# A change to a kernel

A Trainium2 kernel in raw Bass. Each change is traced through the code before it is run; then its result is given, and at the end why.

## The inputs

From the reference program:

~~~python
D_MODEL = 1024
BATCH = 1
SEQ = 128
DEPTH = 2
DEC_BATCH = 1
DEC_SEQ = 256
PAST_LEN = 128
GRID_W = 64
A_HEADS = 4
A_DH = 64
A_DV = 128
B_HEADS = 8
B_DH = 64
NA_ROWS = 8
NA_COLS = 16
C_HEADS = 4
C_DK = 64
C_DV = 128
RET_CHUNK = 128
N_BRANCH = 3
N_EXPERTS = 16
EXPERT_FF = 1024
EC_FACTOR = 2
ROPE_BASE = 10000.0
EPS = 1e-6
Q_BLOCK = 128
NEG_INF = -1e30
A_QK = A_HEADS * 2 * A_DH
A_V = A_HEADS * A_DV
B_W = B_HEADS * B_DH
C_QK = C_HEADS * C_DK
C_V = C_HEADS * C_DV
D_IN = 2 * A_QK + A_V + 3 * B_W + 2 * C_QK + 2 * C_V + N_BRANCH * D_MODEL
kernel_name = 'hybrid_diffusion_trunk_step'
~~~

The reference program's inputs, by name, type and shape:

~~~text
x_prompt: float32 [1, 128, 1024]
x_sample: float32 [1, 256, 1024]
cache_a_k: float32 [1, 2, 128, 4, 2, 64]
cache_a_v: float32 [1, 2, 128, 4, 128]
cache_b_k: float32 [1, 2, 128, 8, 64]
cache_b_v: float32 [1, 2, 128, 8, 64]
state_c_fwd: float32 [1, 2, 4, 64, 128]
state_c_bwd: float32 [1, 2, 4, 64, 128]
c: float32 [1, 1024]
c_ctx: float32 [1024]
w_mod: float32 [2, 1024, 6144]
b_mod: float32 [2, 6144]
norm_mix: float32 [2, 1024]
norm_ffn: float32 [2, 1024]
w_in: float32 [2, 1024, 7680]
diff_lambda: float32 [2, 4, 64]
diff_norm: float32 [2, 512]
na_rpb: float32 [2, 8, 15, 31]
ret_decay: float32 [2, 2, 4]
ret_norm: float32 [2, 512]
w_proj_a: float32 [2, 512, 1024]
w_proj_b: float32 [2, 512, 1024]
w_proj_c: float32 [2, 512, 1024]
w_out: float32 [2, 1024, 1024]
w_router: float32 [2, 1024, 16]
w_exp_gate: float32 [2, 16, 1024, 1024]
w_exp_up: float32 [2, 16, 1024, 1024]
w_exp_down: float32 [2, 16, 1024, 1024]
norm_final: float32 [1024]
~~~

## The kernel

This version passes the check below. Parts that the changes do not touch are left out, as marked.

~~~python
import math
from contextlib import ExitStack
import numpy as np
import concourse.bass as bass
from concourse import mybir
F32 = mybir.dt.float32
ALU = mybir.AluOpType
ACT = mybir.ActivationFunctionType
AX_X = mybir.AxisListType.X
P = 128
D = 1024
KD = D // P
NBLK = 3
T = NBLK * P
CTX = slice(0, P)
LAT = slice(P, T)
DEPTH = 2
GRID_W = 64
HEADS_A = 4
HEADS_B = 8
HEADS_C = 4
RPB_ROWS, RPB_COLS = 15, 31
NE = 16
CAP_CTX = 2 * P // NE
CAP_LAT = 2 * (T - P) // NE
SLOTS = CAP_CTX + CAP_LAT
HALF = P // 2
EPS = 1e-6
SCALE = 64 ** -0.5
NEG = -1e30
SLAB = 512
RING = 4
DENSE_SLABS = 32
EXPERT_SLABS = 6
MOD_AHEAD = 4
DVE_MODULATES = ((0, 2, 3, 5, 6), (2, 4, 7))
CONST_AT = {}
# ... lines 38 to 44 left out
CONST_COLS = _at
def shape_constants():
    t = np.zeros((P, CONST_COLS), np.float32)
    def put(name, value):
        a, b = CONST_AT[name]
        t[:, a:b] = value
# ... lines 51 to 80 left out
    put("gather_experts", np.tile(np.eye(32)[:, 0:NE], (4, 1)))
# ... lines 82 to 91 left out
def build(nc, x_rows, cvec, cache_k, cache_v, state_f, state_b, w_mod, layer_vectors, layer_scalars,
          w_in, rpb_rev, w_pa, w_pb, w_pc, w_out, w_router, w_gate, w_up, w_down, norm_final, const_in,
          y_out, new_ak, new_av, new_bk, new_bv, new_sf, new_sb):
    ctx = ExitStack()
    sems = []
    def sb(name, shape):
        return ctx.enter_context(nc.sbuf_tensor(name, shape, F32))
    def sem(name):
        s = ctx.enter_context(nc.semaphore(name))
        sems.append(s)
        return s
    with ctx:
        ring = sb("ring", [P, RING, KD, SLAB])
        xT = sb("xT", [P, KD, T])
        hT = sb("hT", [P, KD, T])
        const = sb("const", [P, CONST_COLS])
        dense = sb("dense", [P, 13824])
        silu_c = sb("silu_c", [P, KD, 32])
        modT = sb("modT", [P, 48, 2])
        scale_mix = sb("scale_mix", [P, KD, 2])
        scale_ffn = sb("scale_ffn", [P, KD, 2])
        vec_rows = sb("vec_rows", [72, P])
        vecT = sb("vecT", [P, 72])
        square = sb("square", [P, 2, T])
        rs = sb("rs", [P, T])
        tmp = sb("tmp", [P, 2, T])
        wide = sb("wide", [P, 2, KD, SLAB])
        wide_cols = wide[:].rearrange("p u k n -> p (u k n)")
        merged = wide_cols[:, 0:KD * T].rearrange("p (k t) -> p k t", k=KD)
        bias0 = wide_cols[:, KD * T:KD * T + 2048].rearrange("p (r c) -> p r c", c=GRID_W)
        probs = wide_cols[:, KD * T + 2048:KD * T + 2048 + 4 * T].rearrange("p (a b t) -> p a b t", a=2, b=2)
        probsT = wide_cols[:, KD * T + 2048 + 4 * T:KD * T + 2048 + 8 * T].rearrange("p (a b t) -> p a b t", a=2, b=2)
        assert KD * T + 2048 + 8 * T == 2 * KD * SLAB
        akcT = sb("akcT", [P, 4, P])
        bkcT = sb("bkcT", [P, 4, P])
        small = sb("small", [P, 2, 8])
        layer_rows = sb("layer_rows", [P, 4 * 64 + 8 + 2])
        lam_rows = layer_rows[:, 0:256].rearrange("p (a d) -> p a d", a=4)
        decay = layer_rows[:, 256:264]
        layer_c = layer_rows[:, 264:266]
        lamb = sb("lamb", [P, 8])
        gain_a = sb("gain_a", [P, 4])
# ... lines 134 to 143 left out
        def c_(name):
            a, b = CONST_AT[name]
            return const[:, a:b]
# ... lines 147 to 149 left out
        AQ, AK, BQ, BK, CQ, CK, CG = 0, 4, 8, 12, 16, 18, 20
# ... lines 151 to 173 left out
        def carve(n):
            nonlocal at
            at += n
            return dense[:, at - n:at]
# ... lines 178 to 194 left out
        psum = ctx.enter_context(nc.psum_tensor("psum", [P, 8, SLAB], F32))
        Z = [0, 1]
        S = [2, 3]
        TR = [4, 7]
        O = [5, 6]
        slab_in = [sem(f"slab_in{i}") for i in range(EXPERT_SLABS)]
        mod_in = [ctx.enter_context(nc.semaphore(f"mod_in{i}")) for i in range(MOD_AHEAD)]
        router_in = sem("router_in")
        rows_in = sem("rows_in")
        small_in = sem("small_in")
# ... lines 205 to 216 left out
        c_ready = sem("c_ready")
        c_zero = sem("c_zero")
        vec_tr = sem("vec_tr")
        vec_ready = sem("vec_ready")
# ... lines 221 to 321 left out
        V, A_, G, M = nc.vector, nc.scalar, nc.gpsimd, nc.tensor
        def chain(eng, s):
            n = 0
            def then(ins):
                nonlocal n
                n += 1
                ins.then_inc(s, 1)
                eng.wait_ge(s, n)
            return then
        def clear_all(used):
            with nc.Block() as block:
                @block.sync
                def _(sp):
                    for s in used[0::5]:
                        sp.sem_clear(s)
                @block.tensor
                def _(pe):
                    for s in used[1::5]:
                        pe.sem_clear(s)
                @block.vector
                def _(dve):
                    for s in used[2::5]:
                        dve.sem_clear(s)
                @block.scalar
                def _(sc):
                    for s in used[3::5]:
                        sc.sem_clear(s)
                @block.gpsimd
                def _(pool):
                    for s in used[4::5]:
                        pool.sem_clear(s)
        def mod_ahead(sp, of_layer, j):
            sp.dma_start(ring[:, j], w_mod[of_layer].rearrange("(k p) n -> p k n", p=P)[:, :, j * SLAB:(j + 1) * SLAB]
                         ).then_inc(mod_in[j], 16)
        def sum_squares(dve, first):
            dve.wait_ge(sq_ready, first + 2)
            V.tensor_tensor(sum_sq, square[:, 0, :], square[:, 1, :], ALU.add).then_inc(sq_used, 2)
            for k in range(2, KD):
                dve.wait_ge(sq_used, first + k)
                dve.wait_ge(sq_ready, first + k + 1)
                V.tensor_tensor(sum_sq, sum_sq, square[:, k % 2, :], ALU.add).then_inc(sq_used, 1)
        def transpose(out, in_):
            n = in_.shape[0]
            return M.matmul(out, in_, ident[0:n, 0:n], start=True, stop=True, is_transpose=True)
        x_in = hT[:].rearrange("p k t -> p (k t)").rearrange("p (b d) -> p b d", b=NBLK)
        with nc.Block() as block:
            @block.sync
            def _(sp):
                sp.dma_start(vec_rows[0:2 * KD, :], cvec.rearrange("g (k p) -> (g k) p", p=P)).then_inc(rows_in, 16)
                sp.dma_start(const[:], const_in).then_inc(rows_in, 16)
                sp.dma_start(x_in, x_rows.rearrange("(b p) d -> p b d", p=P)).then_inc(rows_in, 16)
                for j in range(MOD_AHEAD):
                    mod_ahead(sp, 0, j)
            @block.tensor
            def _(pe):
                pe.wait_ge(rows_in, 48)
                for k in range(KD):
                    if k >= 4:
                        pe.wait_ge(x_ev, k - 3)
                    for b in range(NBLK):
                        last = transpose(psum[:, k % 4, b * P:(b + 1) * P], x_in[:, b, k * P:(k + 1) * P])
                    last.then_inc(x_tr, 1)
                transpose(psum[:, 4, 0:2 * KD], vec_rows[0:2 * KD, :]).then_inc(vec_tr, 1)
            @block.vector
            def _(dve):
                for k in range(KD):
                    dve.wait_ge(x_tr, k + 1)
                    V.tensor_copy(xT[:, k, :], psum[:, k % 4, 0:T]).then_inc(x_ev, 1)
            @block.gpsimd
            def _(pool):
                G.memset(silu_c[:], 0.0).then_inc(c_zero, 1)
                G.memset(w_r[:], 0.0)
            @block.scalar
            def _(sc):
                sc.wait_ge(vec_tr, 1)
                sc.wait_ge(c_zero, 1)
                A_.activation(silu_c[:, :, 0:2].rearrange("p k g -> p g k"),
                              psum[:, 4, 0:2 * KD].rearrange("p (g k) -> p g k", g=2), ACT.Silu).then_inc(c_ready, 1)
        clear_all([rows_in, x_tr, x_ev, vec_tr, c_zero, c_ready])
        with nc.Fori(0, DEPTH) as layer:
            with nc.Block() as block:
                START_FILL = [("mod", 0), ("mod", 1), ("modT", 0), ("mod", 2), ("modT", 1), ("mod", 3), ("modT", 2), ("modT", 3)]
                Z_FIRST = 11
                A_FILL = [[("z", Z_FIRST + t)] for t in range(14)]
                B_FILL = ([[("norm", t), ("z", 25 + t)] for t in range(4)] + [[("z", 25 + t)] for t in range(4, 8)]
                          + [[("mod", 4), ("mod", 5)], [("modT", 4), ("mod", 6), ("modT", 5)], [("mod", 7), ("modT", 6), ("mod", 8)],
                             [("modT", 7), ("mod", 9), ("modT", 8)], [("mod", 10), ("modT", 9), ("mod", 11)], [("modT", 10), ("modT", 11)]])
                FILL = START_FILL + [("z", g) for g in range(Z_FIRST)] + [x for step in A_FILL + B_FILL for x in step]
                FILLERS = len(FILL)
                def f_of(kind, i):
                    return FILL.index((kind, i))
                def mod_rows(j):
                    if j < 4:
                        return probsT.rearrange("p a b t -> p (a b t)")[:, (j % 2) * SLAB:(j % 2 + 1) * SLAB]
                    return (square, tmp)[j % 2][:].rearrange("p u t -> p (u t)")[:, 0:SLAB]
                parts_start = probsT.rearrange("p a b t -> p (a b t)")[:, 2 * SLAB:2 * SLAB + P]
                def mod_parts(j):
                    return parts_start[:, 32 * j:32 * j + 32] if j < 4 else rs[:, 32 * (j - 4):32 * (j - 3)]
                Z_GROUPS = ([(0, j, "T") for j in range(4)] + [(1, j, "T") for j in range(4)]
                            + [(2, j, "rows") for j in range(NBLK)]
                            + [(3, j, "T") for j in range(4)] + [(4, j, "T") for j in range(4)]
                            + [(5, j, "rows") for j in range(NBLK)]
                            + [(6, j, "T") for j in range(4)] + [(7, j, "rows") for j in range(NBLK)]
                            + [(8, j, "T") for j in range(4)])
                SCATTER_ORDER = [4 * (q // 2) + 2 * half + q % 2 for q in range(4) for half in range(2)]
                UNITS = 12
                A_STEPS = UNITS + 2
                SLABS = ([("mod", j) for j in range(MOD_AHEAD)] + [("w_in", j) for j in range(9)] + [("mod", j) for j in range(4, 12)]
                         + [x for b in range(3) for x in (("w_in", 9 + 2 * b), ("branch", b), ("w_in", 10 + 2 * b))] + [("w_out", 0), ("w_out", 1)])
                assert len(SLABS) == DENSE_SLABS
                def slab_source(n):
                    kind, j = SLABS[n]
                    w = [w_pa, w_pb, w_pc][j] if kind == "branch" else {"mod": w_mod, "w_in": w_in, "w_out": w_out}[kind]
                    rows = w[layer].rearrange("(k p) n -> p k n", p=P)
                    return rows if kind == "branch" else rows[:, :, j * SLAB:(j + 1) * SLAB]
                def slab_into(n):
                    if SLABS[n][0] == "branch":
                        return ring[:, n % RING].rearrange("p k n -> p (k n)").rearrange("p (k n) -> p k n", k=4)
                    return ring[:, n % RING]
                def expert_slab(s):
                    return ring[:, s] if s < RING else wide[:, s - RING]
                def chunk_ready_wait(eng, mixer, k):
                    by_dve = DVE_MODULATES[mixer]
                    if k in by_dve:
                        eng.wait_ge(h_dve, (len(DVE_MODULATES[0]) if mixer else 0) + by_dve.index(k) + 1)
                    else:
                        eng.wait_ge(h_act, (KD - len(DVE_MODULATES[0]) if mixer else 0) + sum(c not in by_dve for c in range(k)) + 1)
                def wait_slab_free(eng, n):
                    kind, j = SLABS[n]
                    if kind == "mod":
                        eng.wait_ge(z_full, f_of("mod", j) + 1)
                    elif kind == "w_in" and j < 9:
                        last_group = max(g for g, (slab, _, _) in enumerate(Z_GROUPS) if slab == j)
# ... lines 455 to 462 left out
                def _(sp):
                    sp.dma_start(vec_rows[:], layer_vectors[layer]).then_inc(small_in, 16)
                    sp.dma_start(layer_rows[:], bass.AP(layer_scalars.tensor, layer_scalars.offset + layer * 266, [[0, P], [1, 266]])).then_inc(small_in, 16)
                    sp.dma_start(kc_rows, cache_k[layer]).then_inc(keys_in, 16)
                    for n in range(MOD_AHEAD, DENSE_SLABS):
                        wait_slab_free(sp, n - RING)
                        sp.dma_start(slab_into(n), slab_source(n)).then_inc(slab_in[n % RING], 16)
                        if n == MOD_AHEAD + 2:
                            sp.dma_start(vc_rows, cache_v[layer]).then_inc(values_in, 16)
                            sp.dma_start(w_r[:, :, 0:NE], w_router[layer].rearrange("(k p) e -> p k e", p=P)).then_inc(router_in, 16)
                            for d, src in enumerate((state_f, state_b)):
                                sp.dma_start(state0[:, d], src[layer].rearrange("(c i) k e -> (i k) c e", c=2)).then_inc(state_in, 16)
                            for b in range(2):
                                for half in range(2):
                                    q_row = 2 * b + half
                                    skew = bass.AP(rpb_rev.tensor,
                                                   rpb_rev.offset + layer * (HEADS_B * RPB_ROWS * RPB_COLS) + ((7 - q_row) * HEADS_B * RPB_COLS + 15 - (GRID_W - 1)),
                                                   [[1, GRID_W], [RPB_COLS, 4 * HEADS_B], [1, GRID_W]])
                                    sp.dma_start(bias[b][GRID_W * half:GRID_W * (half + 1)], skew).then_inc(bias_in, 16)
                    def load(expert, s):
                        w = (w_gate, w_up, w_down)[s // 2]
                        sp.dma_start(expert_slab(s), w[layer, expert].rearrange("(k p) n -> p k n", p=P)[:, :, (s % 2) * SLAB:(s % 2 + 1) * SLAB]
                                     ).then_inc(slab_in[s], 16)
                    def wait_used(expert, s):
                        sp.wait_ge((gate_h, up_h, down_full)[s // 2], expert * 2 + (s % 2 + 1))
                    for s in (0, 1, 5, 2, 3, 4):
                        if s < RING:
                            wait_slab_free(sp, DENSE_SLABS - RING + s)
                        elif s == 5:
                            sp.wait_ge(br_read, 3 * KD)
                        else:
                            sp.wait_ge(w_full, KD)
                            sp.wait_ge(stored, 32)
                        load(0, s)
                    with sp.Fori(0, NE - 1) as expert:
                        for s in range(EXPERT_SLABS):
                            wait_used(expert, s)
                            load(expert + 1, s)
                    for j in range(MOD_AHEAD):
                        wait_used(NE - 1, j)
                        mod_ahead(sp, DEPTH - 1 - layer, j)
                @block.gpsimd
                def _(pool):
                    link = chain(pool, pool_link)
                    pool.wait_ge(decay_exp, 1)
                    four = [P, 4, P]
                    link(G.tensor_tensor(in_decay[:], in_decay[:], c_("is_below").unsqueeze(1).to_broadcast(four), ALU.mult))
                    link(G.tensor_tensor(bwd_decay[:], bwd_decay[:], c_("is_above").unsqueeze(1).to_broadcast(four), ALU.mult))
                    G.tensor_tensor(in_decay[:], in_decay[:], bwd_decay[:], ALU.add).then_inc(in_decay_ready, 1)
                    pool.wait_ge(bias_in, 64)
                    for b in bias:
                        G.tensor_tensor(b, b, c_("window").unsqueeze(1).to_broadcast([P, 32, GRID_W]), ALU.add).then_inc(bias_ready, 1)
                    pool.wait_ge(cg_exp, 1)
                    G.tensor_scalar(cg_sig, cg_sig, 1.0, None, ALU.add).then_inc(cg_one, 1)
                    pool.wait_ge(br_full, 3 * KD)
                    G.memset(acc, 0.0).then_inc(acc_zero, 1)
                @block.tensor
                def _(pe):
                    def slab_here(n):
                        pe.wait_ge(slab_in[n % RING], 16 * (n // RING))
                    def bank_free(f):
                        if f >= 2:
                            pe.wait_ge(z_read, f - 1)
                        return Z[f % 2]
                    def norm_sum(bank, n):
                        pe.wait_ge(sq_used, n)
                        M.matmul(psum[:, bank, 0:T], ones, sum_sq, start=True, stop=True).then_inc(nsum, 1)
# ... lines 530 to 543 left out
                    def mod_transposed(j):
                        f = f_of("modT", j)
                        pe.wait_ge(z_read, max(f_of("mod", j) + 1, f - 1))
                        for c in range(4):
                            last = transpose(psum[:, Z[f % 2], c * P:(c + 1) * P], mod_rows(j)[:, c * P:(c + 1) * P])
                        last.then_inc(z_full, 1)
                    def z_group(g):
                        slab, j, kind = Z_GROUPS[g]
                        n = SLABS.index(("w_in", slab))
                        f = f_of("z", g)
                        if j == 0:
                            slab_here(n)
                        bank = bank_free(f)
                        cols = slice(j * P, (j + 1) * P)
                        for k in range(KD):
                            if g == 0:
                                chunk_ready_wait(pe, 0, k)
                            if kind == "T":
                                last = M.matmul(psum[:, bank, 0:T], ring[:, n % RING, k, cols], hT[:, k, :], start=k == 0, stop=k == KD - 1)
                            else:
                                last = M.matmul(psum[:, bank, :], hT[:, k, cols], ring[:, n % RING, k, :], start=k == 0, stop=k == KD - 1)
                        last.then_inc(z_full, 1)
                    def a_norm(t):
                        f = f_of("norm", t)
                        pe.wait_ge(a_sq, t + 1)
                        M.matmul(psum[:, bank_free(f), 0:T], ones, square[:, t % 2, :], start=True, stop=True).then_inc(z_full, 1)
                    def rotated(c):
                        pe.wait_ge(z_read, f_of("z", c) + 1)
                        if c == 0:
                            pe.wait_ge(rs_ready, 1)
                        if c >= 2:
                            pe.wait_ge(rope_done, c - 1)
                        M.matmul(psum[:, S[c % 2], 0:2 * P], c_("rot"), zT[:, AQ + c, LAT], start=True, stop=True).then_inc(rot_full, 1)
                    def fill(step):
                        for kind, i in step:
                            {"mod": mod_slab, "modT": mod_transposed, "z": z_group, "norm": a_norm}[kind](i)
                    fill(START_FILL[:3])
                    pe.wait_ge(small_in, 16 * 2)
                    transpose(psum[:, TR[1], 0:72], vec_rows[:, :]).then_inc(vec_tr, 1)
                    norm_sum(S[0], KD)
                    fill(START_FILL[3:])
                    for g in range(Z_FIRST):
                        z_group(g)
                        if g >= 2 and g - 2 < 8:
                            rotated(g - 2)
                    pe.wait_ge(keys_in, 16)
                    for rows, bank in ((akc_rows, O[0]), (bkc_rows, O[1])):
                        for c in range(4):
                            last = transpose(psum[:, bank, c * P:(c + 1) * P], rows[:, c * P:(c + 1) * P])
                        last.then_inc(kc_tr, 1)
                    def keys_in_rows(first, bank):
                        for c in range(4):
                            last = transpose(psum[:, bank, c * P:(c + 1) * P], zT[:, first + c, CTX])
                        last.then_inc(ko_tr, 1)
                    keys_in_rows(AK, TR[0])
                    pe.wait_ge(rope_done, 8)
                    pe.wait_ge(kc_ev, 2)
                    pe.wait_ge(values_in, 16)
# ... lines 602 to 687 left out
                    def c_att(h):
                        c, i = divmod(h, 2)
                        part = slice(64 * i, 64 * i + 64)
                        if h >= 2:
                            pe.wait_ge(att_ready, h - 1)
                        for b in range(NBLK):
                            blk = slice(b * P, (b + 1) * P)
                            last = M.matmul(psum[:, S[h % 2], blk], zT[part, CK + c, blk], zT[part, CQ + c, blk], start=True, stop=True)
                        last.then_inc(att_full, 1)
# ... lines 697 to 714 left out
                    def c_mean(h):
                        if h == 0:
                            pe.wait_ge(st_ev, 1)
                        pe.wait_ge(co_read, h + 1)
                        if h >= 1:
                            pe.wait_ge(ccen, h)
                        M.matmul(psum[:, TR[0], 0:T], ones, c_raw[:, h % 2, :], start=True, stop=True).then_inc(cmean_full, 1)
                    def c_var(h):
                        pe.wait_ge(csq, h + 1)
                        if h >= 1:
                            pe.wait_ge(crs, h)
                        M.matmul(psum[:, TR[1], 0:T], ones, square[:, h % 2, :], start=True, stop=True).then_inc(cvar_full, 1)
                    for m in range(3 * KD):
                        branch, j = divmod(m, KD)
# ... lines 729 to 800 left out
                    def gather(e, blocks):
                        for b in blocks:
                            for half in range(2):
                                last = M.matmul(psum[HALF * half:HALF * (half + 1), O[0], :], pick[:, e, b, :],
                                                h_rows[:, b, half * SLAB:(half + 1) * SLAB], start=b == 0, stop=b == NBLK - 1)
                            if b == NBLK - 1:
                                last.then_inc(xg_full, 1)
                    def gathered_transposed(expert):
                        pe.wait_ge(xg_read, expert + 1)
                        for q in range(4):
                            last = transpose(psum[:, O[1], q * P:(q + 1) * P], xg[:, q * P:(q + 1) * P])
                        last.then_inc(xt_full, 1)
                    def expert_step(pair, e, last_expert):
                        def nth(per_expert, x):
                            return pair * (2 * per_expert) + (e * per_expert + x)
                        def product(s, bank, signal, lhs):
                            before = DENSE_SLABS // RING - 1 if s < RING else 0
                            pe.wait_ge(slab_in[s], pair * (16 * 2) + 16 * (before + e + 1))
                            w = expert_slab(s)
                            for k in range(KD):
                                for half in range(2):
                                    last = M.matmul(psum[HALF * half:HALF * (half + 1), bank, (s % 2) * 256:(s % 2 + 1) * 256], lhs(k),
                                                    w[:, k, half * 256:(half + 1) * 256], start=k == 0, stop=k == KD - 1)
                            last.then_inc(signal, 1)
                        def xg_half(k):
                            return xgT[:, k % 4, k // 4, :]
# ... lines 827 to 872 left out
                def _(sc):
                    link = chain(sc, act_link)
                    def squares(first):
                        for k in range(KD):
                            if first + k >= 2:
                                sc.wait_ge(sq_used, first + k - 1)
                            if first:
                                sc.wait_ge(w_read, k + 1)
                            A_.activation(square[:, k % 2, :], xT[:, k, :], ACT.Square).then_inc(sq_ready, 1)
                    def inverse_rms(bank, n):
                        sc.wait_ge(nsum, n)
                        link(A_.activation(rs[:], psum[:, bank, 0:T], ACT.Ln, scale=1.0 / D, bias=c_("eps")))
                        A_.activation(rs[:], rs[:], ACT.Exp, scale=-0.5).then_inc(rs_ready, 1)
                    def modulate(mixer, scale, shift):
                        for k in range(KD):
                            if k not in DVE_MODULATES[mixer]:
                                sc.wait_ge(norm_mul, mixer * KD + k + 1)
                                for g, cols in enumerate((CTX, LAT)):
                                    last = A_.activation(hT[:, k, cols], hT[:, k, cols], ACT.Identity,
                                                         bias=modT[:, shift + k, g:g + 1], scale=scale[:, k, g:g + 1])
                                last.then_inc(h_act, 1)
                    A_.preload_act_table_set("natural_log_exp_and_others")
                    squares(0)
                    def read_mod(j):
                        f = f_of("mod", j)
                        sc.wait_ge(z_full, f + 1)
                        if j == 4:
                            sc.wait_ge(a_done, 4)
                        A_.activation(mod_rows(j), psum[:, Z[f % 2], :], ACT.Copy).then_inc(z_read, 1)
                    def read_modT(j):
                        f = f_of("modT", j)
                        sc.wait_ge(z_full, f + 1)
                        A_.activation(mod_parts(j).rearrange("p (c q g) -> p c q g", c=4, q=4),
                                      psum[:, Z[f % 2], :].rearrange("p (c q w) -> p c q w", c=4, q=4)[:, :, :, 0:2],
                                      ACT.Copy).then_inc(z_read, 1)
                    def read_z(g):
                        slab, j, kind = Z_GROUPS[g]
                        f = f_of("z", g)
                        sc.wait_ge(z_full, f + 1)
                        if kind == "rows":
                            mixer = {2: 0, 5: 1, 7: 2}[slab]
                            A_.activation(v_rows[:, mixer, j, :], psum[:, Z[f % 2], :], ACT.Copy).then_inc(z_read, 1)
                        else:
                            chunk = {0: AQ, 1: AK, 3: BQ, 4: BK, 6: CQ, 8: CG}[slab] + j
                            s = SCALE if chunk in (CK, CK + 1) else 1.0
                            A_.activation(zT[:, chunk, :], psum[:, Z[f % 2], 0:T], ACT.Copy, scale=s).then_inc(z_read, 1)
                    def read_norm(t):
                        f = f_of("norm", t)
                        sc.wait_ge(z_full, f + 1)
                        if t >= 2:
                            sc.wait_ge(a_done, t - 1)
                        A_.activation(tmp[:, t % 2, :], psum[:, Z[f % 2], 0:T], ACT.Ln, scale=1.0 / P, bias=c_("eps")).then_inc(z_read, 1)
                        sc.wait_ge(z_read, f + 1)
                        A_.activation(tmp[:, t % 2, :], tmp[:, t % 2, :], ACT.Exp, scale=-0.5).then_inc(nrs, 1)
                    def read(step):
                        for kind, i in step:
                            {"mod": read_mod, "modT": read_modT, "z": read_z, "norm": read_norm}[kind](i)
# ... lines 930 to 958 left out
                    for n, (dst, bank) in enumerate(((akcT, O[0]), (bkcT, O[1]))):
                        sc.wait_ge(kc_tr, n + 1)
                        A_.activation(dst[:].rearrange("p c t -> p (c t)"), psum[:, bank, :], ACT.Copy).then_inc(kc_ev, 1)
                    sc.wait_ge(z_read, f_of("z", 10) + 1)
                    sc.dma_start(new_av[layer], v_rows[:, 0, 0, :]).then_inc(v_stored, 16)
                    sc.wait_ge(ko_tr, 1)
                    sc.wait_ge(in_decay_ready, 1)
                    A_.activation(keys_out, psum[:, TR[0], :], ACT.Copy).then_inc(ko_ev, 1)
                    sc.wait_ge(ko_ev, 1)
                    sc.dma_start(new_ak[layer], keys_out).then_inc(ko_st, 16)
# ... lines 969 to 982 left out
                    def read_pT(n):
                        keys = P if n % NBLK == 0 else T
                        sc.wait_ge(pT_full, n + 1)
                        if n >= 2:
                            sc.wait_ge(o_full, n - 1)
                        A_.activation(probsT[:, n % 2, 0, 0:keys], psum[:, TR[0], 0:keys], ACT.Copy).then_inc(pT_act, 1)
                    def read_o(n):
                        mixer, u = divmod(n, UNITS)
                        if u % NBLK == NBLK - 1:
                            c = u // NBLK
                            sc.wait_ge(o_full, n + 1)
                            A_.activation(zT[:, (AQ, BQ)[mixer] + c, :], psum[:, O[c % 2], 0:T], ACT.Copy).then_inc(o_read, 1)
                    for t in range(A_STEPS):
                        if t < UNITS:
# ... lines 997 to 1017 left out
                    sc.wait_ge(ko_st, 16)
                    A_.activation(keys_out, psum[:, TR[0], :], ACT.Copy).then_inc(ko_ev, 1)
                    sc.wait_ge(ko_ev, 2)
                    sc.dma_start(new_bk[layer], keys_out).then_inc(ko_st, 16)
# ... lines 1022 to 1025 left out
                    sc.wait_ge(st_full, 1)
                    A_.activation(ctx_state.rearrange("p d c e -> p (d c e)"), psum[:, TR[0], :], ACT.Copy).then_inc(st_ev, 1)
                    sc.wait_ge(st_ev, 1)
                    for d, out in enumerate((new_sf, new_sb)):
                        sc.dma_start(out[layer].rearrange("(c i) k e -> (i k) c e", c=2), ctx_state[:, d]).then_inc(stored, 16)
                    for m in range(3 * KD):
# ... lines 1032 to 1035 left out
                        if 3 <= m <= HEADS_C + 2:
                            h = m - 3
                            sc.wait_ge(cvar_full, h + 1)
                            if h >= 2:
                                sc.wait_ge(c_done, h - 1)
                            A_.activation(c_rs[:, h % 2, :], psum[:, TR[1], 0:T], ACT.Ln, scale=1.0 / P, bias=c_("eps")).then_inc(crs, 1)
                            sc.wait_ge(crs, h + 1)
                            A_.activation(c_rs[:, h % 2, :], c_rs[:, h % 2, :], ACT.Exp, scale=-0.5).then_inc(crs_read, 1)
                        if 1 <= m <= HEADS_C:
                            h = m - 1
                            sc.wait_ge(co_full, h + 1)
                            if h >= 2:
                                sc.wait_ge(c_done, h - 1)
                            A_.activation(c_raw[:, h % 2, :], psum[:, O[h % 2], 0:T], ACT.Copy).then_inc(co_read, 1)
                        sc.wait_ge(gate_full, m + 1)
                        if m >= 2:
# ... lines 1052 to 1058 left out
                    for n in range(2 * NBLK):
                        sc.wait_ge(hr_tr, n + 1)
                        A_.activation(h_rows[:, n // 2, (n % 2) * 512:(n % 2 + 1) * 512], psum[:, O[n % 2], :], ACT.Copy).then_inc(hr_ev, 1)
                    sc.wait_ge(ko_st, 32)
                    sc.wait_ge(stored, 32)
                    A_.preload_act_table(ACT.Silu)
                    def read_gathered(expert):
                        sc.wait_ge(xg_full, expert + 1)
                        A_.activation(xg, psum[:, O[0], :], ACT.Copy).then_inc(xg_read, 1)
                    def expert_step(pair, e, last_expert):
                        expert = pair * 2 + e
                        sc.wait_ge(gate_h, pair * 4 + (2 * e + 2))
                        A_.activation(act, psum[:, S[0], :], ACT.Silu).then_inc(silu_ready, 1)
                        sc.wait_ge(ht_full, expert + 1)
                        A_.activation(hidT.rearrange("p q h s -> p (q h s)"), psum[:, TR[0], :], ACT.Copy).then_inc(ht_read, 1)
                        if not last_expert:
                            read_gathered(pair * 2 + (e + 1))
                        sc.wait_ge(down_full, pair * 4 + (2 * e + 2))
                        A_.activation(out_rows, psum[:, TR[1], :], ACT.Copy).then_inc(down_read, 1)
                    read_gathered(0)
                    with sc.Fori(0, NE // 2 - 1) as pair:
# ... lines 1080 to 1084 left out
                def _(dve):
                    then = chain(dve, dve_link)
                    def normed(mixer, is_modulated, scale, shift):
                        dve.wait_ge(rs_ready, 1 + mixer)
                        for k in range(KD):
                            V.tensor_tensor(hT[:, k, :], xT[:, k, :], rs[:], ALU.mult).then_inc(norm_mul, 1)
                        is_modulated()
                        for k in DVE_MODULATES[mixer]:
                            dve.wait_ge(norm_mul, mixer * KD + k + 1)
                            for g, cols in enumerate((CTX, LAT)):
                                last = V.tensor_scalar(hT[:, k, cols], hT[:, k, cols], scale[:, k, g:g + 1], modT[:, shift + k, g:g + 1],
                                                       ALU.mult, ALU.add)
                            last.then_inc(h_dve, 1)
                    def first_modulation():
                        dve.wait_ge(z_read, f_of("modT", 3) + 1)
                        then(V.reduce_sum(modT[:, 0:16, :], parts_start.rearrange("p (c q g) -> p c g q", q=4, g=2), axis=AX_X))
                        then(V.tensor_tensor(modT[:, 0:16, :], modT[:, 0:16, :], vecT[:, 0:16].unsqueeze(2).to_broadcast([P, 16, 2]), ALU.add))
                        V.scalar_tensor_tensor(out=scale_mix[:], in0=modT[:, 8:16, :], scalar=1.0,
                                               in1=vecT[:, 48:56].unsqueeze(2).to_broadcast([P, KD, 2]), op0=ALU.add, op1=ALU.mult).then_inc(mod1_ready, 1)
                        dve.wait_ge(mod1_ready, 1)
                    sum_squares(dve, 0)
                    dve.wait_ge(vec_tr, 1)
                    V.tensor_copy(vecT[:], psum[:, TR[1], 0:72]).then_inc(vec_ready, 1)
                    dve.wait_ge(vec_ready, 1)
                    normed(0, first_modulation, scale_mix, 0)
                    dve.wait_ge(small_in, 16 * 2)
                    pairs = lam_rows.rearrange("p (a i) d -> p a i d", i=2)
                    prod = gate_e[0][:, 0:P].rearrange("p (a d) -> p a d", a=2)
# ... lines 1113 to 1168 left out
                    for t in range(A_STEPS):
# ... lines 1170 to 1172 left out
                        if 1 <= t <= UNITS:
# ... lines 1174 to 1176 left out
                            dve.wait_ge(o_full, n - 1)
                            V.tensor_copy(probsT[:, n % 2, 1, 0:keys], psum[:, TR[1], 0:keys]).then_inc(pT_dve, 1)
                        if t < 4:
                            dve.wait_ge(nrs, t + 1)
# ... lines 1181 to 1205 left out
                    V.scalar_tensor_tensor(out=scale_ffn[:], in0=modT[:, 32:40, :], scalar=1.0,
                                           in1=vecT[:, 56:64].unsqueeze(2).to_broadcast([P, KD, 2]), op0=ALU.add, op1=ALU.mult).then_inc(mod2_ready, 1)
                    dve.wait_ge(mod2_ready, 1)
                    dve.wait_ge(in_decay_ready, 1)
# ... lines 1210 to 1245 left out
                    def add_square(k):
                        dve.wait_ge(sq_ready, KD + k + 1)
                        if k:
                            dve.wait_ge(sq_used, KD + k)
                            V.tensor_tensor(sum_sq, sum_sq, square[:, k % 2, :], ALU.add).then_inc(sq_used, 1)
                        else:
                            V.tensor_copy(sum_sq, square[:, 0, :]).then_inc(sq_used, 1)
# ... lines 1253 to 1264 left out
                    dve.wait_ge(lgT_full, 1)
                    V.tensor_copy(tmp[:, 1, :], psum[:, TR[1], 0:T]).then_inc(lgT_read, 1)
                    dve.wait_ge(lg_full, 1)
                    logits = psum[:, TR[0], 0:NBLK * NE].rearrange("p (b e) -> p b e", b=NBLK)
# ... lines 1269 to 1281 left out
                    def then_of(part, ins):
                        steps[part] += 1
                        ins.then_inc(top_link[part], 1)
                    def wait_for(part):
                        if steps[part]:
                            dve.wait_ge(top_link[part], steps[part])
# ... lines 1288 to 1309 left out
                    def choose(e, expert):
                        column = bass.ds(expert, 1)
                        for b in range(NBLK):
                            last = V.tensor_scalar(pick[:, e, b, :], c_("slot"), slot_of[:, b, column], None, ALU.is_equal)
                        last.then_inc(pick_ready, 1)
                        for b in range(NBLK):
                            last = V.tensor_scalar(pick_g[:, e, b, :].rearrange("p (h s) -> p h s", h=2), c_("slot").unsqueeze(1).to_broadcast([P, 2, HALF]),
                                                   slot_of[:, b, column], aff[:, b, column], ALU.is_equal, ALU.mult)
                        last.then_inc(pick_g_ready, 1)
                    def read_gatheredT(expert):
                        dve.wait_ge(xt_full, expert + 1)
                        V.tensor_copy(xgT.rearrange("p q h s -> p (q h s)"), psum[:, O[1], :]).then_inc(xt_read, 1)
                    def residual(k, experts_sum):
                        for g, cols in enumerate((CTX, LAT)):
                            last = V.scalar_tensor_tensor(out=xT[:, k, cols], in0=experts_sum[:, cols], scalar=modT[:, 40 + k, g:g + 1],
                                                          in1=xT[:, k, cols], op0=ALU.mult, op1=ALU.add)
                        return last
# ... lines 1327 to 1352 left out
                    choose(0, 0)
                    read_gatheredT(0)
                    with dve.Fori(0, NE // 2 - 1) as pair:
                        for e in range(2):
                            expert_step(pair, e, False)
                    for e in range(2):
                        expert_step(NE // 2 - 1, e, e == 1)
            clear_all(sems)
        BY_DVE = (3, 5)
        def wait_copied(eng, n):
            if n in BY_DVE:
                eng.wait_ge(rows_dve, BY_DVE.index(n) + 1)
            else:
                eng.wait_ge(rows_act, sum(i not in BY_DVE for i in range(n)) + 1)
        y_rows = hT[:].rearrange("p k t -> p (k t)").rearrange("p (b d) -> p b d", b=NBLK)
        with nc.Block() as block:
            @block.sync
            def _(sp):
                sp.dma_start(vec_rows[0:KD, :], norm_final.rearrange("(k p) -> k p", p=P)).then_inc(small_in, 16)
                for n in range(2 * NBLK):
                    half, b = divmod(n, NBLK)
                    wait_copied(sp, n)
                    cols = slice(half * SLAB, (half + 1) * SLAB)
                    sp.dma_start(y_out[b * P:(b + 1) * P, cols], y_rows[:, b, cols]).then_inc(stored, 16)
                sp.wait_ge(stored, 16 * 2 * NBLK)
                for s in mod_in:
                    sp.wait_ge(s, 16 * (DEPTH + 1))
            @block.scalar
            def _(sc):
                for k in range(KD):
                    if k >= 2:
                        sc.wait_ge(sq_used, k - 1)
                    A_.activation(square[:, k % 2, :], xT[:, k, :], ACT.Square).then_inc(sq_ready, 1)
                sc.wait_ge(nsum, 1)
                link = chain(sc, act_link)
                link(A_.activation(rs[:], psum[:, S[0], 0:T], ACT.Ln, scale=1.0 / D, bias=c_("eps")))
                A_.activation(rs[:], rs[:], ACT.Exp, scale=-0.5).then_inc(rs_ready, 1)
                for n in range(2 * NBLK):
                    if n not in BY_DVE:
                        sc.wait_ge(hr_tr, n + 1)
                        A_.activation(y_rows[:, n % NBLK, (n // NBLK) * SLAB:(n // NBLK + 1) * SLAB], psum[:, n % 4, :], ACT.Copy).then_inc(rows_act, 1)
            @block.vector
            def _(dve):
                sum_squares(dve, 0)
                dve.wait_ge(vec_tr, 1)
                V.tensor_copy(vecT[:, 0:KD], psum[:, TR[1], 0:KD]).then_inc(vec_ready, 1)
                dve.wait_ge(vec_ready, 1)
                dve.wait_ge(rs_ready, 1)
                for k in range(KD):
                    V.scalar_tensor_tensor(out=xT[:, k, :], in0=xT[:, k, :], scalar=vecT[:, k:k + 1], in1=rs[:],
                                           op0=ALU.mult, op1=ALU.mult).then_inc(h_ready, 1)
                for n in BY_DVE:
                    dve.wait_ge(hr_tr, n + 1)
                    V.tensor_copy(y_rows[:, n % NBLK, (n // NBLK) * SLAB:(n // NBLK + 1) * SLAB], psum[:, n % 4, :]).then_inc(rows_dve, 1)
            @block.tensor
            def _(pe):
                pe.wait_ge(small_in, 16)
                transpose(psum[:, TR[1], 0:KD], vec_rows[0:KD, :]).then_inc(vec_tr, 1)
                pe.wait_ge(sq_used, KD)
                M.matmul(psum[:, S[0], 0:T], ones, sum_sq, start=True, stop=True).then_inc(nsum, 1)
                for n in range(2 * NBLK):
                    half, b = divmod(n, NBLK)
                    if b == 0:
                        pe.wait_ge(h_ready, 4 * (half + 1))
                    if n == 0:
                        pe.wait_ge(rs_ready, 1)
                    if n >= 4:
                        wait_copied(pe, n - 4)
                    for j in range(4):
                        last = transpose(psum[:, n % 4, j * P:(j + 1) * P], xT[:, half * 4 + j, b * P:(b + 1) * P])
                    last.then_inc(hr_tr, 1)
_OUTS = [("y_prompt", (1, P, D)), ("y_sample", (1, T - P, D)), ("new_a_k", (1, DEPTH, P, HEADS_A, 2, 64)),
         ("new_a_v", (1, DEPTH, P, HEADS_A, 128)), ("new_b_k", (1, DEPTH, P, HEADS_B, 64)),
         ("new_b_v", (1, DEPTH, P, HEADS_B, 64)), ("new_c_fwd", (1, DEPTH, HEADS_C, 64, 128)),
         ("new_c_bwd", (1, DEPTH, HEADS_C, 64, 128))]
def kernel(**inputs):
# ... lines 1429 to 1454 left out
    for name, value in feeds:
        value = _np.ascontiguousarray(value)
        arrays[f"in_{name}"] = value
        args.append(nc.dram_tensor(f"in_{name}", value.shape, _mybir.dt.from_np(value.dtype), kind="ExternalInput").ap())
    shapes = [("y", (T, D)), ("ak", (DEPTH, P, 512)), ("av", (DEPTH, P, 512)), ("bk", (DEPTH, P, 512)),
              ("bv", (DEPTH, P, 512)), ("sf", (DEPTH, HEADS_C, 64, P)), ("sb", (DEPTH, HEADS_C, 64, P))]
    for name, shape in shapes:
        args.append(nc.dram_tensor(f"out_{name}", shape, _mybir.dt.float32, kind="ExternalOutput").ap())
# ... lines 1463 to 1468 left out
~~~

## The check

Each version is built for the chip and then run in the instruction-level simulator with its race detector on. The run must end, and the outputs must be finite and agree with the reference within bounds. A version can fail by a data race, a semaphore race, a deadlock, NaN or inf, wrong values, a read of memory that it has not written, or a refusal by the build. The simulator fills memory that was never written with NaN and refuses most reads of bytes that still belong to an earlier tile. The race detector takes semaphore waits and drains, with what follows from them, as order. Queue order serves between TensorE's matmuls and transposes, except in the row-tile case below; on another engine it does not order a compute instruction's write after an earlier compute instruction's read, whatever the distance. It also counts as data races, when nothing orders them, two engines on one PSUM bank and 32-partition quadrant, reads included; two matmuls from different row tiles of one tiling mode into one bank and quadrant; and two Pool instructions in which different Q7 cores both read or both write the same 16 partitions, the cores being counted from each operand's start partition. A wait on an engine's compute instruction covers its earlier compute instructions. Most reads of SBUF or PSUM bytes last written under another tensor's name are refused, padding included.

## Change 1, to the kernel above

~~~diff
--- before.py
+++ after.py
@@ -112,6 +112,7 @@
         scale_ffn = sb("scale_ffn", [P, KD, 2])
         vec_rows = sb("vec_rows", [72, P])
         vecT = sb("vecT", [P, 72])
+        final_gain = sb("final_gain", [P, KD])
         square = sb("square", [P, 2, T])
         rs = sb("rs", [P, T])
         tmp = sb("tmp", [P, 2, T])
@@ -368,25 +369,28 @@
             @block.sync
             def _(sp):
                 sp.dma_start(vec_rows[0:2 * KD, :], cvec.rearrange("g (k p) -> (g k) p", p=P)).then_inc(rows_in, 16)
+                sp.dma_start(vec_rows[2 * KD:3 * KD, :], norm_final.rearrange("(k p) -> k p", p=P)).then_inc(rows_in, 16)
                 sp.dma_start(const[:], const_in).then_inc(rows_in, 16)
                 sp.dma_start(x_in, x_rows.rearrange("(b p) d -> p b d", p=P)).then_inc(rows_in, 16)
                 for j in range(MOD_AHEAD):
                     mod_ahead(sp, 0, j)
             @block.tensor
             def _(pe):
-                pe.wait_ge(rows_in, 48)
+                pe.wait_ge(rows_in, 64)
                 for k in range(KD):
                     if k >= 4:
                         pe.wait_ge(x_ev, k - 3)
                     for b in range(NBLK):
                         last = transpose(psum[:, k % 4, b * P:(b + 1) * P], x_in[:, b, k * P:(k + 1) * P])
                     last.then_inc(x_tr, 1)
-                transpose(psum[:, 4, 0:2 * KD], vec_rows[0:2 * KD, :]).then_inc(vec_tr, 1)
+                transpose(psum[:, 4, 0:3 * KD], vec_rows[0:3 * KD, :]).then_inc(vec_tr, 1)
             @block.vector
             def _(dve):
                 for k in range(KD):
                     dve.wait_ge(x_tr, k + 1)
                     V.tensor_copy(xT[:, k, :], psum[:, k % 4, 0:T]).then_inc(x_ev, 1)
+                dve.wait_ge(vec_tr, 1)
+                V.tensor_copy(final_gain[:], psum[:, 4, 2 * KD:3 * KD])
             @block.gpsimd
             def _(pool):
                 G.memset(silu_c[:], 0.0).then_inc(c_zero, 1)
@@ -403,8 +407,8 @@
                 START_FILL = [("mod", 0), ("mod", 1), ("modT", 0), ("mod", 2), ("modT", 1), ("mod", 3), ("modT", 2), ("modT", 3)]
                 Z_FIRST = 11
                 A_FILL = [[("z", Z_FIRST + t)] for t in range(14)]
-                B_FILL = ([[("norm", t), ("z", 25 + t)] for t in range(4)] + [[("z", 25 + t)] for t in range(4, 8)]
-                          + [[("mod", 4), ("mod", 5)], [("modT", 4), ("mod", 6), ("modT", 5)], [("mod", 7), ("modT", 6), ("mod", 8)],
+                B_FILL = ([[("norm", t), ("z", 25 + t)] for t in range(4)] + [[("z", 25 + t)] for t in range(4, 7)]
+                          + [[("mod", 4), ("mod", 5), ("modT", 4)], [("z", 32), ("modT", 5)], [("mod", 6)], [("mod", 7), ("modT", 6), ("mod", 8)],
                              [("modT", 7), ("mod", 9), ("modT", 8)], [("mod", 10), ("modT", 9), ("mod", 11)], [("modT", 10), ("modT", 11)]])
                 FILL = START_FILL + [("z", g) for g in range(Z_FIRST)] + [x for step in A_FILL + B_FILL for x in step]
                 FILLERS = len(FILL)
@@ -578,9 +582,9 @@
                         for kind, i in step:
                             {"mod": mod_slab, "modT": mod_transposed, "z": z_group, "norm": a_norm}[kind](i)
                     fill(START_FILL[:3])
+                    norm_sum(S[0], KD)
                     pe.wait_ge(small_in, 16 * 2)
                     transpose(psum[:, TR[1], 0:72], vec_rows[:, :]).then_inc(vec_tr, 1)
-                    norm_sum(S[0], KD)
                     fill(START_FILL[3:])
                     for g in range(Z_FIRST):
                         z_group(g)
@@ -1368,7 +1372,6 @@
         with nc.Block() as block:
             @block.sync
             def _(sp):
-                sp.dma_start(vec_rows[0:KD, :], norm_final.rearrange("(k p) -> k p", p=P)).then_inc(small_in, 16)
                 for n in range(2 * NBLK):
                     half, b = divmod(n, NBLK)
                     wait_copied(sp, n)
@@ -1394,20 +1397,15 @@
             @block.vector
             def _(dve):
                 sum_squares(dve, 0)
-                dve.wait_ge(vec_tr, 1)
-                V.tensor_copy(vecT[:, 0:KD], psum[:, TR[1], 0:KD]).then_inc(vec_ready, 1)
-                dve.wait_ge(vec_ready, 1)
                 dve.wait_ge(rs_ready, 1)
                 for k in range(KD):
-                    V.scalar_tensor_tensor(out=xT[:, k, :], in0=xT[:, k, :], scalar=vecT[:, k:k + 1], in1=rs[:],
+                    V.scalar_tensor_tensor(out=xT[:, k, :], in0=xT[:, k, :], scalar=final_gain[:, k:k + 1], in1=rs[:],
                                            op0=ALU.mult, op1=ALU.mult).then_inc(h_ready, 1)
                 for n in BY_DVE:
                     dve.wait_ge(hr_tr, n + 1)
                     V.tensor_copy(y_rows[:, n % NBLK, (n // NBLK) * SLAB:(n // NBLK + 1) * SLAB], psum[:, n % 4, :]).then_inc(rows_dve, 1)
             @block.tensor
             def _(pe):
-                pe.wait_ge(small_in, 16)
-                transpose(psum[:, TR[1], 0:KD], vec_rows[0:KD, :]).then_inc(vec_tr, 1)
                 pe.wait_ge(sq_used, KD)
                 M.matmul(psum[:, S[0], 0:T], ones, sum_sq, start=True, stop=True).then_inc(nsum, 1)
                 for n in range(2 * NBLK):
~~~

### Trace

1. The hunks in diff order.
 - SBUF: a new tensor `final_gain`, [128, 8] fp32.
 - First block, sync: a fourth DMA, `norm_final` into `vec_rows[16:24, :]`, on `rows_in`.
 - First block, tensor: the wait on `rows_in` goes from 48 to 64, and the last transpose grows from 16 to 24 rows, into bank 4, columns 0:24.
 - First block, vector: two new lines, a wait on `vec_tr` and a copy of bank 4, columns 16:24, into `final_gain`.
 - `B_FILL`: `("z", 32)`, `("mod", 4)`, `("mod", 5)`, `("modT", 4)`, `("modT", 5)` and `("mod", 6)` change place, in banks `Z` = 0, 1 and on `z_full`/`z_read`.
 - Layer, tensor: `norm_sum(S[0], KD)` moves in front of the `small_in` wait and the `vec_tr` transpose.
 - Final block: the `norm_final` DMA, its transpose, the `vecT` copy and their waits go; the scale operand becomes `final_gain[:, k:k + 1]`.

2. Space and shapes. `final_gain` takes 32 bytes per partition; the full total cannot be formed because the length of `const` is not printed, and the growth is tiny. `vec_rows` is [72, 128], so rows 16:24 exist. `transpose` takes n = 24 and uses `ident[0:24, 0:24]`, output [128, 24] fp32 at bank 4: 96 bytes, legal. `norm_final` has 1024 elements, which gives [8, 128] after the rearrange.

3. `rows_in` count. Four DMAs of 16 give 64, and `pe.wait_ge(rows_in, 64)` asks for all of them, so a partial mix of engine completions cannot satisfy it. The three `vec_rows`, `const` and `x_in` writes are all landed before PE reads. The three row ranges do not overlap. `clear_all` names `rows_in`. This closes.

4. Bank 4 in the first block. The writer is `transpose(psum[:, 4, 0:3 * KD], ...).then_inc(vec_tr, 1)`. The x transposes use `k % 4`, banks 0 to 3 only. After `vec_tr` reaches 1 there are now two readers:
 - ScalarE: `sc.wait_ge(vec_tr, 1)`, `sc.wait_ge(c_zero, 1)`, then an activation whose input is `psum[:, 4, 0:2 * KD]`.
 - VectorE: `dve.wait_ge(vec_tr, 1)`, then `V.tensor_copy(final_gain[:], psum[:, 4, 2 * KD:3 * KD])`.
 Both span partitions 0 to 127, so all four quadrants of bank 4 are shared. Does anything order one against the other?

5. ScalarE's chain: `vec_tr` from PE and `c_zero` from Pool. Its only increment is `c_ready`, and no printed line of this block waits on `c_ready`. VectorE's chain: `x_tr` 1 to 8 and then `vec_tr`; its increments are `x_ev`. PE waits on `x_ev` with `k - 3`, so for k = 4 to 7 it waits for 1 to 4. The highest wait, 4, covers the first four xT copies and not the new copy, which increments nothing. No path therefore leads from the activation to the copy, nor from the copy to the activation.

6. Could timing keep them apart? PE issues the bank-4 transpose right after the k = 7 group. VectorE still has the k = 7 copy of 384 columns to do, while ScalarE may start at once. That may separate them in time on one run, but it is not an order, and the check takes only waits and drains as order. The Trainium skill's page on PSUM says that two different engines on one bank and quadrant at the same time collide, two reads at disjoint columns included. Columns 0:16 against 16:24 thus give no protection. The finding is a PSUM bank conflict in the first block.

7. In the old code only ScalarE read bank 4 in this block, and VectorE stayed in banks 0 to 3. The conflict is new with the added copy.

8. `B_FILL` lengths. Before: 8 + 6 = 14 steps; after: 4 + 3 + 7 = 14. The entries are the same set: z 25 to 32, mod 4 to 11, modT 4 to 11. `Z_GROUPS` has 4+4+3+4+4+3+4+3+4 = 33 groups, so z 32 is the last of slab 8, at SLABS index 12. Mod 7 has index 16 and reuses that ring slot; it stays after z 32. Mods 4, 5 and 6 are indices 13, 14 and 15 and reuse w_in 5, 6 and 7, consumed by z 28 at the latest. No ring cycle appears.

9. Row buffers in the new order: mod 4 writes `square`, mod 5 `tmp`, modT 4 reads `square`, z 32, modT 5 reads `tmp`, mod 6 writes `square`. `read_mod(6)` waits for `z_full` past modT 4, so `square` is free. For modT 4, f = f(mod 4) + 2, and its wait is `z_read` of f(mod 4) + 1 = f - 1, which also frees its bank. For modT 5 the wait is the larger of f(mod 5) + 1 and f - 1, both reachable by earlier reads. Where the reader of z 32 for the gate sits among the ScalarE steps is left out, so its position cannot be checked.

10. Moved `norm_sum`. PE now waits `sq_used` 8 before the `vec_tr` transpose. VectorE runs `sum_squares(dve, 0)` before its own `vec_tr` wait, and ScalarE runs `squares(0)` first, so the 8 arrive without `vec_tr`. Banks 2 and 7 are distinct. No cycle forms.

11. Final block. `small_in`, `vec_tr` and `vec_ready` lose producers and consumers together; no printed wait on them remains there. `final_gain` is written under its own name in the first block, before the end of that block, and no printed line rewrites it, so it still holds the gain. The values would be right.

12. Weighing. The printed fill order, the moved sum and the final block show no fault, with the left-out gate reader unverified. The unordered ScalarE and VectorE reads of bank 4 come in the very first block, ahead of any layer work, and hold on every schedule for a detector that reasons by waits. The forecast is a data race by PSUM bank conflict.

Verdict before the run: it fails with a data race (chance of passing: 4 in 100).

### Result

The version failed with a data race.

~~~text
PsumBankConflict: PSUM bank conflict (core 0): Activation READ(psum) and the earlier DVE READ(psum) both use PSUM bank 4, partitions 0-31, and nothing orders them: the earlier instruction is DVE instruction #9 and engine Activation is only synchronized with DVE instructions through #4.
Prior Instruction I-111 : DVE TensorCopy wait:S[vec_tr]>=1 out=[dt.float32@final_gain_set:[[8, 128], [1, 8]]] in=[dt.float32@psum_set+2064:[[4096, 128], [1, 8]]] 
Current Instruction I-120 : ACT Activation wait:S[c_zero]>=1 out=[dt.float32@silu_c_set:[[256, 128], [1, 2], [32, 8]]] in=[dt.float32@psum_set+2048:[[4096, 128], [1, 16]], 0, 1, 0] func=ActivationFunctionType.Silu  update:S[c_ready]++1
~~~

## Trying a fix

Steps 4 and 5 found this fault: I-111 is the added DVE copy into `final_gain`, I-120 the ACT Silu into `silu_c`, both reading bank 4. One must wait for the other; the existing `c_ready` increment lets the added copy wait while leaving ScalarE untouched.

~~~diff
--- before.py
+++ after.py
@@ -391,4 +391,5 @@
                     V.tensor_copy(xT[:, k, :], psum[:, k % 4, 0:T]).then_inc(x_ev, 1)
                 dve.wait_ge(vec_tr, 1)
+                dve.wait_ge(c_ready, 1)
                 V.tensor_copy(final_gain[:], psum[:, 4, 2 * KD:3 * KD])
             @block.gpsimd
~~~

The copy now follows the completed activation, so the two bank 4 reads are ordered. No cycle forms: ScalarE needs only `vec_tr` and `c_zero`, and neither depends on the copy. `c_ready` reaches 1 once and is already in `clear_all`. The remaining risk is a fault hidden so far in the reordered `B_FILL`, since the reader of the gate groups among the ScalarE steps is left out. The printed waits of that order hold, so a pass is likelier. Chance of passing: 82 in 100.

The patched version passed the check.

The run confirms that the added wait cures the fault: the copy follows the Silu activation. The patched version was not run on a chip. It gives up only the overlap of the two bank 4 reads, which was the fault, and keeps the whole change. "One must wait for the other" is too narrow: both reads on one engine would also do. No run tested the reordered `B_FILL` or the moved `norm_sum` alone.

## Why change 1 failed

The deciding rule is in the check's text and on the Trainium skill's PSUM page: two engines on one bank and 32-partition quadrant need an order, read against read included, and disjoint columns do not help. In the first kernel ScalarE alone read bank 4 in this block, so no wait between readers was needed there.

By the skill page, reads that overlap in time on trn2 raise `PSUM_COLLISION` and mostly return wrong data. Whether these two short reads overlap on a chip was not run.

The trace in hindsight. The forecast was right, and steps 4 and 5 decided it. Step 3 is false in "The three `vec_rows`, `const` and `x_in` writes" and "The three row ranges": the block has two `vec_rows` DMAs, rows 0:16 and 16:24, hence two ranges and four DMAs on `rows_in`; its count of 64 stands. Step 8 lists the entries of `B_FILL` incompletely: `("norm", 0)` to `("norm", 3)` belong to it too, and they are unchanged. Step 9 left the place of the reader of `("z", 32)` open: `read_z` is printed, but the ScalarE lines that call it are left out. The patched version keeps the new `B_FILL`, the moved `norm_sum` and the shortened final block, so the check raised nothing against them or that reader's place.

To carry over. When a change gives a second engine an access to a PSUM bank and 32-partition quadrant that another engine also uses, look for waits or drains that order the two accesses; different columns of the bank and read-only access do not excuse their absence.
